# A change to a kernel

A Trainium2 kernel in Tile for eight cores. Each change is traced through the code before it is run; then its result is given, and at the end why.

## The inputs

From the reference program:

~~~python
D_MODEL = 4096
BATCH = 1
SEQ = 256
DEPTH = 1
CTX_LEN = 256
GRID_W = 64
MIX_WIDTH = D_MODEL
RET_WIDTH = MIX_WIDTH // 2
CONV_WIDTH = MIX_WIDTH - RET_WIDTH
RET_HEADS = 8
RET_HEAD_DIM = RET_WIDTH // RET_HEADS
RET_CHUNK = 128
CONV_KERNEL = 31
ROPE_BASE = 10000.0
NORM_EPS = 1e-6
IN_COLS = 4 * RET_WIDTH + 3 * CONV_WIDTH
kernel_name = "hymba_retention_conformer_dit_block"
_drawn_inputs = setup_float32
def setup_float32(seed: int = 0) -> dict:
    key = jax.random.key(0)
    ks = jax.random.split(key, 18)
    f32 = jnp.float32
    nrm = lambda k, s: jax.random.normal(k, s, f32)
    base_decay = jnp.log1p(-(2.0 ** (-5.0 - jnp.arange(RET_HEADS, dtype=f32))))
    return {
        "x": nrm(ks[0], (BATCH, SEQ, D_MODEL)),
        "c": nrm(ks[1], (BATCH, D_MODEL)),
        "ctx": nrm(ks[2], (BATCH, CTX_LEN, D_MODEL)),
        "c_ctx": nrm(ks[3], (D_MODEL,)),
        "ada_w": nrm(ks[4], (DEPTH, D_MODEL, 3 * D_MODEL)) * (0.5 * D_MODEL ** -0.5),
        "ada_b": 0.01 * nrm(ks[5], (DEPTH, 3 * D_MODEL)),
        "pre_norm_g": 1.0 + 0.05 * nrm(ks[6], (DEPTH, D_MODEL)),
        "post_norm_g": 1.0 + 0.05 * nrm(ks[7], (DEPTH, D_MODEL)),
        "w_in": nrm(ks[8], (DEPTH, D_MODEL, IN_COLS)) * (D_MODEL ** -0.5),
        "ret_log_decay_fwd": base_decay[None, :] * (1.0 + 0.1 * nrm(ks[9], (DEPTH, RET_HEADS))),
        "ret_log_decay_bwd": base_decay[None, :] * (1.0 + 0.1 * nrm(ks[10], (DEPTH, RET_HEADS))),
        "ret_gn_g": 1.0 + 0.05 * nrm(ks[11], (DEPTH, RET_WIDTH)),
        "conv_dw_w": nrm(ks[12], (DEPTH, CONV_KERNEL, CONV_WIDTH)) * (CONV_KERNEL ** -0.5),
        "conv_dw_b": 0.01 * nrm(ks[13], (DEPTH, CONV_WIDTH)),
        "conv_ln_g": 1.0 + 0.05 * nrm(ks[14], (DEPTH, CONV_WIDTH)),
        "conv_ln_b": 0.01 * nrm(ks[15], (DEPTH, CONV_WIDTH)),
        "w_out": nrm(ks[16], (DEPTH, MIX_WIDTH, D_MODEL)) * (MIX_WIDTH ** -0.5),
    }
def setup_float32(seed=0):
    import zlib
    import numpy as np
    out = dict(_drawn_inputs(seed))
    spreads = {}
    factors = {'ada_b': 4.012,
     'post_norm_g': 3.779,
     'ret_gn_g': 4.552,
     'conv_dw_b': 8.0,
     'conv_ln_g': 6.079,
     'conv_ln_b': 61.407}
    for name, (base, spread) in spreads.items():
        noise = np.random.default_rng([zlib.crc32(name.encode()), seed]).standard_normal(out[name].shape)
        drawn = base * np.exp(spread * noise) if base else spread * noise
        out[name] = __import__('jax').numpy.asarray(drawn.astype(out[name].dtype))
    for name, factor in factors.items():
        out[name] = (out[name] * factor).astype(out[name].dtype)
    return out
def setup_inputs():
    return {k: jnp.asarray(v).astype(jnp.bfloat16) for k, v in setup_float32(0).items()}
~~~

## The kernel

This version passes the check below.

~~~python
import math
import ml_dtypes
import numpy as np
from concourse import bass, mybir
from concourse.libnrt import PhysicalAddress, get_dma_mask_from_physical, logical_to_physical_core_id
F32 = mybir.dt.float32
BF16 = mybir.dt.bfloat16
Alu = mybir.AluOpType
Act = mybir.ActivationFunctionType
EPS = 1e-6
GROUPS = [list(range(8))]
S8 = ("core_a", "core_b", "hbm")
C_COS, C_SIN = 0, 512
C_N = 1024
C1_N = 136
C0_SELV, C0_SEL4, C0_SEL32 = 0, 2, 6
C0_N = 10
def input_shard_spec():
    return {
        "ret_log_decay_fwd": (None, S8),
        "ret_log_decay_bwd": (None, S8),
        "ret_gn_g": (None, S8),
        "conv_dw_w": (None, None, S8),
        "conv_dw_b": (None, S8),
        "conv_ln_g": (None, S8),
        "conv_ln_b": (None, S8),
        "c": (None, S8),
        "c_ctx": (S8,),
        "ada_w": (None, S8, None),
        "w_out": (None, None, S8),
        "post_norm_g": (None, S8),
    }
def _const_tables():
    z = np.zeros((128, C0_N), np.float32)
    z[0:32, C0_SELV] = 1.0
    z[32:64, C0_SELV + 1] = 1.0
    for R in range(8):
        for g in range(2):
            z[2 * R + g, C0_SEL4 + g] = 1.0
        for j in range(4):
            z[4 * R + j, C0_SEL32 + j] = 1.0 / 2048
    inv = (10000.0 ** (-np.arange(64, dtype=np.float32) / 64)).astype(np.float32)
    ang = inv[:, None] * np.concatenate([np.arange(4), np.arange(64)]).astype(np.float32)[None, :]
    cs, sn = np.cos(ang), np.sin(ang)
    t = np.concatenate([np.concatenate([cs, cs], 0), np.concatenate([sn, -sn], 0)], 1)
    return z.astype(ml_dtypes.bfloat16), t.astype(ml_dtypes.bfloat16)
def kernel(tc, ins, outs):
    from contextlib import ExitStack
    with ExitStack() as es:
        _body(tc, ins, outs, es)
def _body(tc, ins, outs, es):
    nc = tc.nc
    ve, ac, pe, gp, sy = nc.vector, nc.scalar, nc.tensor, nc.gpsimd, nc.sync
    out = outs[0]
    x = ins["x"][0].rearrange("(t p) (c r n) -> t p c r n", p=128, c=4, r=8)
    ctx = ins["ctx"][0].rearrange("(t p) (c r n) -> t p c r n", p=128, c=4, r=8)
    ada_w = ins["ada_w"][0].rearrange("(kt p) n -> p kt n", p=128)
    ada_b = ins["ada_b"][0]
    w_in = ins["w_in"][0].rearrange("(kt p) n -> p kt n", p=128)
    w_out = ins["w_out"][0].rearrange("(kt p) n -> p kt n", p=128)
    crow = ins["c"][0].rearrange("(r f) -> r f", f=128)
    ccrow = ins["c_ctx"].rearrange("(r f) -> r f", f=128)
    c0t, c1t = _const_tables()
    c0_d = nc.inline_tensor(c0t, name="consts_a")
    c1_d = nc.inline_tensor(c1t, name="consts_b")
    P = lambda name, bufs=1: es.enter_context(tc.tile_pool(name=name, bufs=bufs))
    pp = P("persist")
    blkp = P("blkp", 19)
    hp = P("hp", 4)
    ep = P("ep", 2)
    tmp = P("tmp", 2)
    latep = P("latep", 4)
    psA = es.enter_context(tc.psum_pool(name="psA", bufs=5))
    psB = es.enter_context(tc.psum_pool(name="psB", bufs=3))
    def T(shape, dt, name):
        return pp.tile(shape, dt, name=name)
    def L(shape, dt, name):
        return latep.tile(shape, dt, name=name, tag="l2k")
    def psb(shape, dt, name):
        return psB.tile(shape, dt, name=name, tag="psB")
    cst0 = T([128, C0_N], BF16, "cst0")
    v2 = T([8, 128], BF16, "v2")
    vb = T([12, 128], BF16, "vb")
    ac.dma_start(v2[0:4, :], crow)
    ac.dma_start(v2[4:8, :], ccrow)
    DEPTH = 4
    issued, gates = [], []
    def after(ld, ins):
        tc.add_manual_dep(ld.ins, ins.ins.name,
                          mybir.DependencyInfo(mybir.DependencyClass.Sync, mybir.DependencyReason.DATA))
    def bulk(ld):
        if len(issued) >= DEPTH:
            after(ld, issued[-DEPTH])
        for g in gates:
            after(ld, g[0])
            g[1] -= 1
        gates[:] = [g for g in gates if g[1]]
        issued.append(ld)
    def hold(i, n=DEPTH):
        gates.append([i, n])
    def blk_halves(view):
        t = blkp.tile([128, 2048], BF16, name="blk", tag="blk")
        a = view.shape[1]
        v = t[:].rearrange("p (a b) -> p a b", a=a)
        def load(i, eng=sy):
            s = slice(i * a // 2, (i + 1) * a // 2)
            ld = eng.dma_start(v[:, s], view[:, s])
            bulk(ld)
            return ld
        return v, load
    def blk(view):
        v, load = blk_halves(view)
        load(0)
        load(1)
        return v
    def ada_view(c, t, h):
        base = 4096 * t + 1024 * c + 512 * h
        return ada_w[:, :, base:base + 512]
    def load_ada(c, t, h):
        return blk(ada_view(c, t, h))
    def w_view(j, kb):
        return w_in[:, 8 * kb:8 * kb + 8, bass.ds(pid[0] * 256 + 2048 * j, 256)]
    def load_w(j, kb):
        W[j, kb] = blk(w_view(j, kb))
    W, ada, pid = {}, {}, []
    xs = T([128, 4, 512], BF16, "xs")
    def load_x(src, g0):
        for t in range(1 if g0 else 2):
            load_xt(src, g0, t)
    def load_xt(src, g0, t):
        return sy.dma_start(xs[:, g0 + t, :].rearrange("p (c r n) -> p c r n", c=4, r=1), src[t][:, :, bass.ds(pid[0], 1), :])
    def load_x1():
        after(load_xt(ctx, 2, 1), x_gate[0])
    x_gate = [None]
    ada[0] = {}
    ada[0][0, 0] = load_ada(0, 0, 0)
    ada[0][0, 1], load_a = blk_halves(ada_view(0, 0, 1))
    load_a(0, ac)
    ac.dma_start(cst0[:], c0_d[:, :])
    pid.append(sy.partition_id())
    load_x(x, 0)
    load_a(1)
    pgr = T([1, 512], BF16, "pgr")
    lgr = T([1, 2], BF16, "lgr")
    ada[0][1, 0] = load_ada(0, 1, 0)
    brow = ada_b.rearrange("(t c r f) -> t c r f", t=3, c=4, r=8)
    for t in range(2):
        sy.dma_start(vb[4 * t:4 + 4 * t, :].rearrange("c (r f) -> c r f", r=1), brow[t][:, bass.ds(pid[0], 1), :])
    sy.dma_start(vb[8:12, :].rearrange("c (r f) -> c r f", r=1),
                 ins["pre_norm_g"][0].rearrange("(c r f) -> c r f", c=4, r=8)[:, bass.ds(pid[0], 1), :])
    sy.dma_start(pgr[:], ins["post_norm_g"][:, :])
    ada[0][1, 1] = load_ada(0, 1, 1)
    sy.dma_start(lgr[:, 0:1], ins["ret_log_decay_fwd"][:, :])
    ORD0 = (4, 1, 2, 5, 6, 3, 0)
    ORD = (1, 2, 4, 5, 6, 3, 0)
    load_w(4, 0)
    sy.dma_start(lgr[:, 1:2], ins["ret_log_decay_bwd"][:, :])
    cst = T([128, C_N], BF16, "cst")
    cst1 = T([128, C1_N], BF16, "cst1")
    v3 = T([128, 256], BF16, "v3")
    pgs = T([128, 512], BF16, "pgs")
    Gg = T([128, 512], BF16, "Gg")
    D = T([128, 256], F32, "D")
    gp.iota(D[:], [[1, 256]], base=0, channel_multiplier=-1, allow_small_or_imprecise_dtypes=True)
    identb = T([128, 128], BF16, "identb")
    identF = T([128, 128], F32, "identF")
    ident, identf = identb[:], identF[:]
    selv = cst0[:, C0_SELV:C0_SELV + 2]
    cosT = cst[:, C_COS:C_COS + 512]
    sinT = cst[:, C_SIN:C_SIN + 512]
    H = [hp.tile([128, 8, 512], BF16, name="H", tag="h") for _ in range(4)]
    G = [T([128, 256], BF16, f"G{c}") for c in range(4)]
    sG2 = [T([128, 128], F32, f"sG2{v}") for v in range(2)]
    rowz = T([128, 131], BF16, "rowz")
    for t in sG2 + G:
        ve.memset(t[:], 0.0)
    cc_cm = tc.collective(replica_groups=GROUPS, sems=14,
                          shared_outs=[g[0:16, :] for g in sG2] + [g[0:64, :] for g in G] + [h[:] for h in H])
    cc = cc_cm.__enter__()
    s_h = [cc.sems[0:2], cc.sems[11:13], cc.sems[2:4], (cc.sems[4], cc.sems[13])]
    s_ss = cc.sems[5:7]
    s_a = cc.sems[7:11]
    ms = tc.manual_schedule(engines={mybir.EngineType.PE})
    ms.__enter__()
    ms2 = tc.manual_schedule(engines={mybir.EngineType.DVE, mybir.EngineType.Activation})
    ms2.__enter__()
    ve.tensor_single_scalar(ident, D[:, 0:128], 0.0, Alu.is_equal)
    ve.tensor_single_scalar(identf, D[:, 0:128], 0.0, Alu.is_equal)
    pv = psb([128, 8], BF16, "pv")
    pe.transpose(pv[:], v2[:], ident[0:8, 0:8])
    csM = T([128, 4, 32], BF16, "csM")
    ve.memset(csM[:], 0.0)
    ac.activation(csM[:, :, 0:2], pv[:].rearrange("p (v k) -> p k v", v=2), Act.Silu)
    bT = T([128, 12], F32, "bT")
    def bias_t():
        pvb = psb([128, 12], BF16, "pvb")
        x_gate[0] = pe.transpose(pvb[:], vb[:], ident[0:12, 0:12])
        ve.tensor_copy(bT[:], pvb[:])
        ve.tensor_scalar_add(bT[:, 4:8], bT[:, 4:8], 1.0)
    cf = T([128, C0_N], F32, "cf")
    ve.tensor_copy(cf[:], cst0[:])
    mhalf = T([128, 2], F32, "mhalf")
    ve.memset(mhalf[:], -0.5)
    epst = T([128, 1], F32, "epst")
    ve.memset(epst[:], EPS)
    onesw = T([128, 512], BF16, "onesw")
    ve.memset(onesw[:], 1.0)
    ones = onesw[:, 0:128]
    for t in (v3, Gg, rowz):
        ve.memset(t[:], 0.0)
    ve.memset(rowz[:, 3:4], 1.0)
    onesf = T([128, 128], F32, "onesf")
    ve.memset(onesf[:], 1.0)
    def stats(v):
        ss = tmp.tile([128, 2], F32, name="ss", tag="ss")
        for g in range(2):
            junk = tmp.tile([128, 512], BF16, name="junk", tag="qb")
            ac.activation(junk[:], xs[:, 2 * v + g, :], Act.Square, accum_out=ss[:, g:g + 1])
        pst2 = psb([2, 128], F32, "pst2")
        pe.matmul(pst2[:], lhsT=ss[:], rhs=identf, start=True, stop=True)
        sr2 = tmp.tile([2, 128], F32, name="sr2", tag="sr2")
        st = ac.copy(sr2[:], pst2[:])
        inc = cc.remote_dma_broadcast_einops(sG2[v][0:16, :], sr2[:], remote_sem=s_ss[v], repeat="R p f -> S (R p) f")
        cc.wait_inc(s_ss[v], inc, acquire=[sG2[v][0:16, :]])
        return st
    warm_ps = psA.tile([128, 512], F32, name="warm_ps", tag="psA")
    def pe_busy(n, wide=128):
        for _ in range(n):
            pe.matmul(warm_ps[:, 0:wide], lhsT=ones, rhs=onesw[:, 0:wide], start=True, stop=True)
    stats(0)
    warm = T([128, 1], F32, "warm")
    ac.activation(warm[:], epst[:], Act.Sqrt)
    last_e = [None]
    Es = {}
    def ada_mm(c, part=None):
        if not part:
            Es[c] = ep.tile([128, 8, 2, 128], BF16, name="E", tag="E")
        E = Es[c]
        for n, (t, h) in enumerate(((0, 0), (0, 1), (1, 0), (1, 1))):
            if part is not None and n // 2 != part:
                continue
            ps = psb([128, 4, 128], F32, "psada") if n < 2 or part else psA.tile([128, 4, 128], F32, name="psada", tag="psA")
            for k in range(4):
                pe.matmul(ps[32 * k:32 * k + 32, :, :], lhsT=csM[:, k, :], rhs=ada[c][t, h][:, k, :],
                          start=True, stop=True, tile_position=(0, 32 * k))
            if h == 0:
                ac.copy(E[:, 0:4, t, :], ps[:])
            else:
                last_e[0] = ve.tensor_copy(E[:, 4:8, t, :], ps[:])
        if part == 0:
            return
        inc = 0
        Ev = E[:].rearrange("p s t q -> p s (t q)")
        for v in range(2):
            inc += cc.remote_dma_broadcast_einops(G[c][32 * v:32 * v + 32, :], Ev[v::32], remote_sem=s_a[c],
                                                  rearrange="R j S f -> S (R j) f")
        cc.wait_inc(s_a[c], inc, acquire=[G[c][0:64, :]])
    xT = T([128, 4, 512], BF16, "xT")
    def x_norm(v):
        p4 = psb([128, 2], F32, "p4")
        pe.matmul(p4[:], lhsT=sG2[v][:], rhs=cf[:, C0_SEL4:C0_SEL4 + 2], start=True, stop=True)
        rs4 = tmp.tile([128, 2], F32, name="rs4", tag="rs4")
        ac.activation(rs4[:], p4[:], Act.Sqrt, bias=epst[:], scale=1.0 / 4096)
        ve.reciprocal(rs4[:], rs4[:])
        for g in range(2):
            ve.tensor_scalar_mul(xs[:, 2 * v + g, :], xs[:, 2 * v + g, :], rs4[:, g:g + 1])
    def x_transpose(v):
        ps = psb([128, 4, 256], BF16, "pstr")
        for c in range(4):
            for g in range(2):
                pe.transpose(ps[:, c, 128 * g:128 * g + 128], xs[:, 2 * v + g, 128 * c:128 * c + 128], ident)
        ve.tensor_copy(xT[:, 0, 256 * v:256 * v + 256], ps[:, 0, :])
        ac.copy(xT[:, 1:4, 256 * v:256 * v + 256], ps[:, 1:4, :])
    def fold(c):
        ps = psb([128, 2, 2], F32, "psfold")
        for t in range(2):
            pe.matmul(ps[:, t, :], lhsT=G[c][:, 128 * t:128 * t + 128], rhs=selv, start=True, stop=True)
        AS = T([128, 2, 2], F32, f"AS{c}")
        ve.tensor_scalar(AS[:, 1, :], ps[:, 1, :], bT[:, 4 + c:5 + c], bT[:, 8 + c:9 + c], Alu.add, Alu.mult)
        ve.tensor_scalar_add(AS[:, 0, :], ps[:, 0, :], bT[:, c:c + 1])
        hl = tmp.tile([128, 512], BF16, name="hl", tag="hl")
        def mod(v):
            s = slice(256 * v, 256 * v + 256)
            return ve.tensor_scalar(hl[:, s], xT[:, c, s], AS[:, 1, v:v + 1], AS[:, 0, v:v + 1], Alu.mult, Alu.add)
        def send(v):
            sm = s_h[c][v]
            s = slice(256 * v, 256 * v + 256)
            inc = cc.remote_dma_broadcast_einops(H[c][:, :, s], hl[:, s], remote_sem=sm, repeat="R p f -> S p R f")
            cc.wait_inc(sm, inc, acquire=[H[c][:, :, s]])
        if c:
            mod(0)
            send(0)
            mod(1)
            send(1)
        return mod, send
    acc = {g: T([128, 512], F32, f"acc{g}") for g in (0, 1, 2, 3, 4, 5, 6, "kc", "vc")}
    def proj(g, kb, mid=None):
        j = {"kc": 1, "vc": 2}.get(g, g)
        c0 = 256 if g in ("kc", "vc") else 0
        ps = psA.tile([128, 512], F32, name="psp", tag="psA")
        wt, ht = W[j, kb], H[kb]
        for h in range(2):
            if h and mid:
                mid()
            o = ps[:, 256 * h:256 * h + 256]
            for k in range(8):
                if j in (2, 3):
                    pe.matmul(o, lhsT=ht[:, k, c0 + 128 * h:c0 + 128 * h + 128], rhs=wt[:, k, :], start=k == 0, stop=k == 7)
                else:
                    pe.matmul(o, lhsT=wt[:, k, 128 * h:128 * h + 128], rhs=ht[:, k, c0:c0 + 256], start=k == 0, stop=k == 7)
        return ps
    GORD0 = (4, 1, 2, 5, "kc", "vc", 6, 3, 0)
    GORD = (1, 2, "kc", "vc", 4, 5, 6, 3, 0)
    W[ORD0[1], 0], load_a = blk_halves(w_view(ORD0[1], 0))
    load_x(ctx, 2)
    load_a(0)
    ada_mm(0, 0)
    x_norm(0)
    ada_mm(0, 1)
    bias_t()
    load_x1()
    x_transpose(0)
    pe_busy(7)
    hold(last_e[0], 1)
    load_a(1)
    mod, send = fold(0)
    hold(mod(0), 1)
    load_w(ORD0[2], 0)
    send(0)
    def tables_a():
        pv3 = psb([128, 2, 128], BF16, "pv3")
        for b in range(2):
            pe.transpose(pv3[:, b, :], v3[:, 128 * b:128 * (b + 1)], ident)
        ve.tensor_copy(v3T[:], pv3[:, :, 0:35])
        ve.memset(wch[:], 0.0)
        ve.tensor_scalar_mul(wch[:, :, 0:31], v3T[:, :, 0:31], 0.5)
    v3T = T([128, 2, 35], F32, "v3T")
    wch = T([128, 2, 32], BF16, "wch")
    lgf = T([128, 2], F32, "lgf")
    mask = T([128, 4, 256], F32, "mask")
    ln16 = T([128, 1], F32, "ln16")
    bfb = T([128, 2], F32, "bfb")
    nlgb = T([128, 1], F32, "nlgb")
    ve.memset(ln16[:], -math.log(16.0))
    D2 = T([128, 256], F32, "D2")
    gp.iota(D2[:], [[-1, 256]], base=0, channel_multiplier=1, allow_small_or_imprecise_dtypes=True)
    mt = lambda jt, n: xs[:, 2 * jt + n // 2, 256 * (n % 2):256 * (n % 2) + 256]
    def mask_dist(jt):
        ve.tensor_scalar(mt(jt, 0), D[:], -128.0 * jt, 0.0, Alu.add, Alu.max)
        ve.tensor_scalar(mt(jt, 1), D2[:], 128.0 * jt, 0.0, Alu.add, Alu.max)
        ve.tensor_scalar_add(mt(jt, 2), D[:], -128.0 * jt)
        ve.tensor_scalar(mt(jt, 3), D[:], 128.0 * jt, 1.0 / 16.0, Alu.not_equal, Alu.mult)
        if jt == 0:
            ve.tensor_scalar(bfb[:], lgf[:], 256.0, -math.log(16.0), Alu.mult, Alu.add)
            ve.tensor_scalar_mul(nlgb[:], lgf[:, 1:2], -1.0)
    me = {}
    def mask_exp(jt):
        ac.activation(mask[:, jt], mt(jt, 0), Act.Exp, bias=ln16[:], scale=lgf[:, 0:1])
        ac.activation(mask[:, 2 + jt], mt(jt, 2), Act.Exp, bias=bfb[:, 0:1], scale=lgf[:, 0:1])
        for n, (src, b, sc) in enumerate(((1, ln16[:], lgf[:, 1:2]), (2, bfb[:, 1:2], nlgb[:]))):
            me[jt, n] = tmp.tile([128, 256], F32, name="me", tag="t1k")
            ac.activation(me[jt, n][:], mt(jt, src), Act.Exp, bias=b, scale=sc)
    def mask_sum(jt):
        ve.tensor_tensor(mask[:, jt], mask[:, jt], me[jt, 0][:], Alu.add)
        ve.tensor_tensor(mask[:, jt], mask[:, jt], mt(jt, 3), Alu.subtract)
        ve.tensor_tensor(mask[:, 2 + jt], mask[:, 2 + jt], me[jt, 1][:], Alu.add)
    dg = T([128, 2, 32, 32], BF16, "dg")
    w4 = T([128, 2, 4, 8], BF16, "w4")
    id32 = T([128, 32], BF16, "id32")
    def spread_taps():
        for j in range(4):
            q = slice(32 * j, 32 * j + 32)
            gp.tensor_copy(id32[q, :], ident[q, q])
            for B in range(4):
                gp.tensor_copy(w4[q, :, B, :], wch[32 * B:32 * B + 32, :, j::4])
    small = []
    def load_small():
        if small:
            o, i = small.pop(0)
            after(sy.dma_start(o, i), issued[-DEPTH])
    def spread_tables():
        for n in range(2):
            for h, v in ((0, cst1[:, 68 * n:68 * n + 4].unsqueeze(2)), (1, cst1[:, 68 * n + 4:68 * n + 68].unsqueeze(1))):
                ac.copy(cst[:, 512 * n + 256 * h:512 * n + 256 * h + 256].rearrange("p (a b) -> p a b", a=4),
                               v.to_broadcast([128, 4, 64]))
    def build_dg(b, i):
        s = slice(16 * i, 16 * i + 16)
        ve.tensor_tensor(dg[:, b, s], w4[:, b].rearrange("p B m -> p (B m)")[:, s].unsqueeze(2).to_broadcast([128, 16, 32]),
                         id32[:].unsqueeze(1).to_broadcast([128, 16, 32]), Alu.mult)
    def store(g, kb, ps):
        if kb == 0:
            ac.copy(acc[g][:], ps[:])
        else:
            ve.tensor_tensor(acc[g][:], ps[:], acc[g][:], Alu.add)
    plg = psA.tile([128, 2], F32, name="plg", tag="psA")
    pe.matmul(plg[:], lhsT=ones[0:1, :], rhs=lgr[:], start=True, stop=True)
    ve.tensor_copy(lgf[:], plg[:])
    pgp = psA.tile([128, 512], F32, name="pgp", tag="psA")
    pe.matmul(pgp[:], lhsT=ones[0:1, :], rhs=pgr[:], start=True, stop=True)
    pe_busy(4, 512)
    hold(stats(1), 1)
    load_w(ORD0[3], 0)
    for kb in range(3):
        for i, g in enumerate(GORD if kb else GORD0):
            if i == 0:
                if kb == 0:
                    small += [(v3[0:31, :], ins["conv_dw_w"][0]),
                              (v3[31:32, :], ins["conv_dw_b"][:, :]),
                              (v3[32:33, :], ins["conv_ln_g"][:, :]),
                              (v3[33:34, :], ins["conv_ln_b"][:, :]),
                              (v3[34:35, :], ins["ret_gn_g"][:, :]),
                              (Gg[32:33, :], ada_b[bass.ds(pid[0] * 512 + 8192, 512)].unsqueeze(0)),
                              (cst1[:], c1_d[:, :])]
                ada[kb + 1] = {}
                for t, h in ((0, 0), (0, 1), (1, 0), (1, 1)):
                    ada[kb + 1][t, h] = load_ada(kb + 1, t, h)
                    load_small()
                for j in (ORD[2:] if kb else ORD0[4:]):
                    load_w(j, kb)
                    load_small()
                for j in (ORD[:2] if kb < 2 else (4, 5)):
                    load_w(j, kb + 1)
            store(g, kb, proj(g, kb, (lambda: x_norm(1)) if kb == 0 and i == 1 else None))
            if kb == 0 and i == 1:
                x_transpose(1)
                mod(1)
                send(1)
            if kb == 0 and i in (4, 5):
                ada_mm(1, i - 4)
            if kb and i == 3:
                ada_mm(kb + 1)
            if kb == 0 and i == 0:
                ac.copy(pgs[:], pgp[:])
            if i == (6 if kb == 0 else 5):
                fold(kb + 1)
            if kb == 0 and i == 7:
                tables_a()
            if kb == 0 and i > 6:
                mask_dist(i - 7)
            if kb == 1 and i == 0:
                mask_exp(0)
            if kb == 1 and i == 1:
                mask_sum(0)
            if kb == 1 and i == 4:
                mask_exp(1)
            if kb == 1 and i == 6:
                mask_sum(1)
            if kb == 1 and i == 0:
                spread_taps()
            if kb == 1 and i == 4:
                spread_tables()
            if kb == 1 and i > 6:
                build_dg(0, i - 7)
            if kb == 2 and i < 2:
                build_dg(1, i)
    ms2.__exit__(None, None, None)
    for j in (6, 3, 0, 1, 2):
        load_w(j, 3)
    wo = {}
    def load_wo(b):
        wo[b] = blk(w_out[:, 4 * b:4 * b + 4, :])
    cc_cm.__exit__(None, None, None)
    stG = T([128, 128], F32, "stG")
    ve.memset(stG[:], 0.0)
    Mc = hp.tile([128, 8, 512], BF16, name="Mc", tag="h")
    Mr = hp.tile([128, 8, 2, 256], BF16, name="Mr", tag="h")
    cc_cm = tc.collective(replica_groups=GROUPS, sems=6, shared_outs=[stG[0:32, :], Gg[0:32, :], Mc[:], Mr[:]])
    cc = cc_cm.__enter__()
    def fin(g, mid=None):
        return proj(g, 3, mid)
    psa = fin(4)
    ve.tensor_tensor(acc[4][:], psa[:], acc[4][:], Alu.add)
    psb_ = fin(5)
    ve.tensor_tensor(acc[5][:], psb_[:], acc[5][:], Alu.add)
    ac.activation(acc[5][:], acc[5][:], Act.Tanh, scale=0.5)
    up = T([128, 2, 288], BF16, "up")
    ve.memset(up[:, :, 0:16], 0.0)
    ve.memset(up[:, :, 270:288], 0.0)
    for b in (0, 1):
        s = slice(256 * b, 256 * b + 256)
        ve.scalar_tensor_tensor(up[:, b, 15:271], acc[5][:, s], 1.0, acc[4][:, s], Alu.add, Alu.mult)
    for b in range(4, 7):
        load_wo(b)
    wo[7], load_a = blk_halves(w_out[:, 28:32, :])
    load_a(0)
    gblk = {}
    def load_gate(b):
        gblk[b] = blk(ada_w[:, :, 8192 + 512 * b:8192 + 512 * b + 512])
    ms3 = tc.manual_schedule(engines={mybir.EngineType.DVE, mybir.EngineType.Activation, mybir.EngineType.Pool})
    ms3.__enter__()
    h2 = lambda t: t[:].rearrange("p (h t) -> p h t", h=2)
    half = lambda b: slice(256 * b, 256 * b + 256)
    u4 = T([128, 2, 4, 288], BF16, "u4")
    for n, (j, B) in enumerate((j, B) for j in range(4) for B in range(4)):
        o, i = u4[32 * j:32 * j + 32, :, B, 0:284], up[32 * B:32 * B + 32, :, j:j + 284]
        if n in (1, 6, 11):
            ac.copy(o, i)
        elif n in (3, 8, 13):
            gp.tensor_copy(o, i)
        else:
            ve.tensor_copy(o, i)
    yc = L([128, 2, 512], BF16, "yc")
    ps6 = fin(6)
    sgc = acc[6]
    ps3 = fin(3)
    sgr = acc[3]
    ve.tensor_tensor(sgc[:], ps6[:], sgc[:], Alu.add)
    for b in range(2):
        pc = psA.tile([128, 256], F32, name="pc", tag="psA")
        for m in range(8):
            for B in range(4):
                pe.matmul(pc[32 * B:32 * B + 32, :], lhsT=dg[:, b, 8 * B + m, :], rhs=u4[:, b, B, 4 * m:4 * m + 256],
                          start=m == 0, stop=m == 7, tile_position=(0, 32 * B))
        if b == 0:
            ve.tensor_tensor(sgr[:], ps3[:], sgr[:], Alu.add)
        ac.activation(yc[:, 0, half(b)], pc[:], Act.Identity, bias=v3T[:, b, 31:32])
        ve.tensor_tensor(yc[:, 1, half(b)], yc[:, 0, half(b)], yc[:, 0, half(b)], Alu.mult)
    st1 = T([4, 128], F32, "st1")
    def row_sums():
        pst = psb([128, 128], F32, "pst")
        for w in range(2):
            for tt in range(2):
                j = 2 * w + tt
                for b in range(2):
                    pe.matmul(pst[:], lhsT=rowz[:, 3 - j:131 - j], rhs=yc[:, w, 256 * b + 128 * tt:256 * b + 128 * tt + 128],
                              start=j + b == 0, stop=j + b == 4)
        hold(ac.copy(st1[:], pst[0:4, :]))
        inc = cc.remote_dma_broadcast_einops(stG[0:32, :], st1[:], remote_sem=cc.sems[0], repeat="R p f -> S (R p) f")
        cc.wait_inc(cc.sems[0], inc, acquire=[stG[0:32, :]])
    ps0 = fin(0, row_sums)
    load_a(1)
    for b in range(5):
        load_gate(b)
    gblk[5], load_a = blk_halves(ada_w[:, :, 8192 + 512 * 5:8192 + 512 * 6])
    load_a(0)
    ac.activation(sgc[:], sgc[:], Act.Silu)
    ac.activation(sgr[:], sgr[:], Act.Silu)
    kT = T([128, 2, 512], BF16, "kT")
    vv = T([128, 2, 512], BF16, "vv")
    qT = T([128, 2, 256], BF16, "qT")
    def rope_a(ps, a):
        qb = tmp.tile([128, 512], BF16, name="qb", tag="qr")
        ve.tensor_tensor(qb[:], ps[:], a[:], Alu.add)
        return qb
    def rope_cos(qb, tag="qb"):
        t1 = tmp.tile([128, 512], BF16, name="t1", tag=tag)
        ve.tensor_tensor(t1[:], qb[:], cosT, Alu.mult)
        return t1
    def rope_rot(qb, eng):
        t2 = tmp.tile([128, 512], BF16, name="t2", tag="qb" if eng is ve else "qr2")
        for o in (0, 64):
            eng.tensor_tensor(t2[o:o + 64, :], qb[64 - o:128 - o, :], sinT[64 - o:128 - o, :], Alu.mult)
            yield t2
    def rope_sin(qb, t1, dst):
        for t2 in rope_rot(qb, ve):
            pass
        ve.tensor_tensor(dst, h2(t1), h2(t2), Alu.add)
    Eg = [ep.tile([128, 8, 256], BF16, name="Eg", tag="E") for _ in range(2)]
    def gate_mm(b):
        psg = psA.tile([128, 512], F32, name="psg", tag="psA") if b in (1, 3, 7) else psb([128, 512], F32, "psg")
        for k in range(4):
            pe.matmul(psg[32 * k:32 * k + 32, :], lhsT=csM[:, k, :], rhs=gblk[b][:, k, :],
                      start=True, stop=True, tile_position=(0, 32 * k))
        for i in range(2):
            (ve.tensor_copy if b > 3 and b % 2 else ac.copy)(Eg[i][:, b, :], psg[:, 256 * i:256 * i + 256])
    qq = rope_a(ps0, acc[0])
    t1q = rope_cos(qq)
    def meanvar(p, name, gap=None):
        mv = T([128, 2, 2], F32, name + "mv")
        var = T([128, 2], F32, name + "var")
        ve.tensor_copy(mv[:], p[:])
        ve.tensor_tensor(var[:], mv[:, 0, :], mv[:, 0, :], Alu.mult)
        ve.tensor_tensor(var[:], mv[:, 1, :], var[:], Alu.subtract)
        ve.tensor_scalar(var[:], var[:], 0.0, EPS, Alu.max, Alu.add)
        gp.tensor_tensor(mv[:, 1, :], var[:], mhalf[:], Alu.pow)
        res = gap() if gap else None
        ve.tensor_tensor(mv[:, 0, :], mv[:, 0, :], mv[:, 1, :], Alu.mult)
        dia = L([128, 2, 2, 2, 128], BF16, name + "dia")
        mvb = T([128, 2, 2], BF16, name + "mvb")
        ve.tensor_copy(mvb[:], mv[:])
        mvl = T([128, 2, 2], F32, name + "mvl")
        ve.tensor_tensor(mvl[:], mv[:], mvb[:], Alu.subtract)
        rep = psb([128, 2, 256], F32, name + "rep")
        mv_gn[0] = mv, mvl
        return dia, rep, res
    mv_gn = [None]
    def replicate(dia, rep, mv, tt):
        for e in range(2):
            for w in range(2):
                ve.tensor_scalar_mul(dia[:, tt, e, w, :], ident, mv[e][:, 1 - w, tt:tt + 1])
            pe.matmul(rep[:, :, 128 * tt:128 * tt + 128], lhsT=ones, rhs=dia[:, tt, e], start=e == 0, stop=e == 1)
    pstc = psb([128, 2, 2], F32, "pstc")
    def token_stats():
        pe.matmul(pstc[:].rearrange("p w t -> p (w t)"), lhsT=stG[:], rhs=cf[:, C0_SEL32:C0_SEL32 + 4], start=True, stop=True)
    ps1 = fin(1, token_stats)
    dia, rep, _ = meanvar(pstc, "ln", lambda: rope_sin(qq, t1q, qT[:]))
    qk = rope_a(ps1, acc[1])
    rot_k = rope_rot(qk, gp)
    next(rot_k)
    def ln_rows():
        for tt in range(2):
            replicate(dia, rep, mv_gn[0], tt)
    pskc = fin("kc")
    psv = fin(2, ln_rows)
    t1k = rope_cos(qk, "qr2")
    t2k = next(rot_k)
    gp.tensor_tensor(kT[:, :, 0:256], h2(t1k), h2(t2k), Alu.add)
    z = h2(acc[4])
    mixc = T([128, 512], BF16, "mixc")
    for b in range(2):
        ve.tensor_tensor(z[:, b], yc[:, 0, half(b)], rep[:, 0, :], Alu.mult)
    for b in range(2):
        ve.tensor_tensor(z[:, b], z[:, b], rep[:, 1, :], Alu.subtract)
        last = ac.activation(z[:, b], z[:, b], Act.Silu, bias=v3T[:, b, 33:34], scale=v3T[:, b, 32:33])
    ac.activation(warm[:], epst[:], Act.Sqrt)
    ve.tensor_tensor(kT[:, :, 256:512], h2(pskc), h2(acc["kc"]), Alu.add)
    for b in range(2):
        ve.tensor_tensor(mixc[:, half(b)], z[:, b], sgc[:, half(b)], Alu.mult)
        sm = cc.sems[(1, 5)[b]]
        inc = cc.remote_dma_broadcast_einops(Mc[:, :, half(b)], mixc[:, half(b)], remote_sem=sm, repeat="R p f -> S p R f")
        cc.wait_inc(sm, inc, acquire=[Mc[:, :, half(b)]])
    hold(last)
    load_a(1)
    load_gate(6)
    load_wo(0)
    load_gate(7)
    for b in range(1, 4):
        load_wo(b)
    xr = {}
    def load_x(tt, h):
        return blk(ins["x"][0, 128 * tt:128 * tt + 128, 2048 * h:2048 * h + 2048].rearrange("p (a b) -> p a b", a=4))
    xr[0] = [load_x(0, h) for h in range(2)]
    ve.tensor_tensor(vv[:, 0], psv[:], acc[2][:], Alu.add)
    psvc = fin("vc")
    PT = L([128, 4, 256], BF16, "PT")
    ve.tensor_tensor(vv[:, 1], psvc[:], acc["vc"][:], Alu.add)
    for jh in (1, 0):
        ps = psA.tile([128, 512], F32, name="pss", tag="psA")
        for j2 in range(2):
            jt = 2 * jh + j2
            for h in range(2):
                pe.matmul(ps[:, 256 * j2:256 * j2 + 256], lhsT=kT[:, h, 128 * jt:128 * jt + 128], rhs=qT[:, h, :],
                          start=h == 0, stop=h == 1)
        ve.tensor_tensor(PT[:, 2 * jh:2 * jh + 2, :], ps[:].rearrange("p (j t) -> p j t", j=2), mask[:, 2 * jh:2 * jh + 2, :], Alu.mult)
    for b in range(4):
        gate_mm(b)
    ms3.__exit__(None, None, None)
    pr = psA.tile([128, 2, 256], F32, name="pret", tag="psA")
    for tt in range(2):
        for jt in range(4):
            pe.matmul(pr[:, tt, :], lhsT=PT[:, jt, 128 * tt:128 * tt + 128], rhs=vv[:, jt // 2, 256 * (jt % 2):256 * (jt % 2) + 256],
                      start=jt == 0, stop=jt == 3)
    st6 = T([128, 2, 6], F32, "st6")
    mvr = T([128, 2, 2], F32, "mvr")
    rsr = T([128, 2], F32, "rsr")
    u = L([128, 2, 256], F32, "u")
    mx = T([128, 2, 256], BF16, "mx")
    for tt in range(2):
        ve.bn_stats(st6[:, tt, :], pr[:, tt, :])
    for tt in range(2):
        ve.bn_aggr(mvr[:, tt, :], st6[:, tt, :])
    ac.activation(rsr[:], mvr[:, :, 1], Act.Sqrt, bias=epst[:])
    for tt in range(2):
        ve.scalar_tensor_tensor(u[:, tt, :], pr[:, tt, :], mvr[:, tt, 0:1], sgr[:, 256 * tt:256 * tt + 256], Alu.subtract, Alu.mult)
    ve.reciprocal(rsr[:], rsr[:])
    for tt in range(2):
        ve.tensor_scalar_mul(mx[:, tt, :], u[:, tt, :], rsr[:, tt:tt + 1])
    halves = (slice(0, 256), slice(256, 512))
    py = [[psA.tile([128, 256], F32, name="py", tag="psA") for _ in range(2)] for _ in range(2)]
    def oproj(half, tt, rs=range(8), order=None, cols=(0, 1)):
        for R, b in order or [(R, b) for R in rs for b in range(2)]:
            w = wo[(4 if half == 0 else 0) + R // 2]
            m = Mc[:, R, 256 * b + 128 * tt:256 * b + 128 * tt + 128] if half == 0 else Mr[:, R, tt, 128 * b:128 * b + 128]
            for n in cols:
                i = pe.matmul(py[tt][n][:], lhsT=m, rhs=w[:, 2 * (R % 2) + b, halves[n]],
                          start=half == 0 and R + b == 0, stop=half == 1 and R == 7 and b == 1)
        return i
    mixr = T([128, 2, 2, 128], BF16, "mixr")
    def ret_out(tt):
        pT = psb([128, 2, 128], BF16, "pT")
        for b in range(2):
            pe.transpose(pT[:, b, :], mx[:, tt, 128 * b:128 * b + 128], ident)
        ve.tensor_scalar_mul(mixr[:, tt, 0, :], pT[:, 0, :], v3T[:, 0, 34:35])
        ac.activation(mixr[:, tt, 1, :], pT[:, 1, :], Act.Identity, scale=v3T[:, 1, 34:35])
        sm = cc.sems[2 if tt == 0 else 4]
        inc = cc.remote_dma_broadcast_einops(Mr[:, :, tt, :], mixr[:, tt].rearrange("p b t -> p (b t)"), remote_sem=sm, repeat="R p f -> S p R f")
        cc.wait_inc(sm, inc, acquire=[Mr[:, :, tt, :]])
    oproj(0, 0, order=[(R, 0) for R in range(8)] + [(R, 1) for R in range(2)])
    ret_out(0)
    ret_out(1)
    F = [hp.tile([128, 8, 512], BF16, name="F", tag="h") for _ in range(2)]
    for f in F:
        gp.memset(f[:], 0.0)
    oproj(0, 0, order=[(R, 1) for R in range(2, 8)])
    oproj(0, 1)
    oproj(1, 0, range(2))
    for b in range(4, 8):
        gate_mm(b)
    oproj(1, 1, range(1))
    inc = 0
    for i in range(2):
        inc += cc.remote_dma_broadcast_einops(Gg[0:32, 256 * i:256 * i + 256], Eg[i][0::32], remote_sem=cc.sems[3],
                                              rearrange="R j S f -> S (R j) f")
    cc.wait_inc(cc.sems[3], inc, acquire=[Gg[0:32, :]])
    cc_cm.__exit__(None, None, None)
    sG = [T([8, 128], F32, f"sG{tt}") for tt in range(2)]
    cc_cm = tc.collective(replica_groups=GROUPS, sems=4, shared_outs=[f[:] for f in F] + [s[:] for s in sG])
    cc = cc_cm.__enter__()
    gpr = acc["kc"]
    on8c = T([8, 1], F32, "on8c")
    ve.memset(on8c[:], 1.0)
    ssy, rr = {}, {}
    yb = [T([128, 512], BF16, f"yb{tt}") for tt in range(2)]
    def row_stats(tt, n):
        p = py[tt][n]
        s = halves[n]
        sq = tmp.tile([128, 512], BF16, name="sq", tag="qb")
        ssy.setdefault(tt, []).append(T([128, 1], F32, f"ssy{tt}_{n}"))
        ac.activation(sq[:, s], p[:], Act.Square, accum_out=ssy[tt][-1][:])
        ve.tensor_tensor(yb[tt][:, s], p[:], gpr[:, s], Alu.mult)
    def row_send(tt):
        pt = psb([1, 128], F32, "pt")
        for n, t in enumerate(ssy[tt]):
            pe.matmul(pt[:], lhsT=t[:], rhs=identf, start=n == 0, stop=n == len(ssy[tt]) - 1)
        sr = T([1, 128], F32, f"sr{tt}")
        cp = ac.copy(sr[:], pt[:])
        inc = cc.remote_dma_broadcast_einops(sG[tt][:], sr[:], remote_sem=cc.sems[2 * tt], repeat="R p f -> S (R p) f")
        cc.wait_inc(cc.sems[2 * tt], inc, acquire=[sG[tt][:]])
        return cp
    def row_rs(tt):
        pt2 = psb([128, 1], F32, "pt2")
        pe.matmul(pt2[:], lhsT=sG[tt][:], rhs=on8c[:], start=True, stop=True)
        rr[tt] = T([128, 1], F32, f"rr{tt}")
        ac.activation(rr[tt][:], pt2[:], Act.Sqrt, bias=epst[:], scale=1.0 / 4096)
        ve.reciprocal(rr[tt][:], rr[tt][:])
    def send_home(tt):
        sm = cc.sems[2 * tt + 1]
        for arm in tc.SwitchCoreId([mybir.EngineType.Pool], n=512):
            me = arm.logical % 8
            phys = [logical_to_physical_core_id(arm.logical - me + r, arm.node_id_4, trn_type="TRN2") for r in range(8)]
            masks = [get_dma_mask_from_physical(p, phys[0]) for p in phys]
            home = PhysicalAddress.from_phys(phys[0])
            if me == 0:
                gp.tensor_copy(F[tt][:, 0, :], yb[tt][:])
                cc.wait_inc(sm, sum(bin(m).count("1") for m in masks[1:]), acquire=[F[tt][:]])
            else:
                cc.remote_dma(F[tt][:, me, :], yb[tt][:], remote_sem=sm, pid=home.pnc, routing_id=home.rid, dma_engine_mask=masks[me])
    def out_dve(tt, rs):
        for R in rs:
            ve.scalar_tensor_tensor(F[tt][:, R, :], F[tt][:, R, :], rr[tt][:], xr[tt][R // 4][:, R % 4, :], Alu.mult, Alu.add)
    dg = {}
    def diag(tt):
        dg[tt] = [T([128, 128], BF16, f"dg{tt}_{i}") for i in range(2)]
        ve.tensor_scalar_mul(dg[tt][0][:], ident, rr[tt][:])
        ve.scalar_tensor_tensor(dg[tt][1][:], ident, rr[tt][:], dg[tt][0][:], Alu.mult, Alu.subtract)
    def out_pe(tt, rs):
        for R in rs:
            ps = psb([128, 512], F32, "po")
            pe.matmul(ps[:], lhsT=ident, rhs=xr[tt][R // 4][:, R % 4, :], start=True, stop=False)
            for i in range(2):
                pe.matmul(ps[:], lhsT=dg[tt][i][:], rhs=F[tt][:, R, :], start=False, stop=i == 1)
            ac.copy(F[tt][:, R, :], ps[:])
    def store_out(tt, parts):
        with tc.If(pid[0] == 0):
            for a, b in parts:
                sy.dma_start(out[0, 128 * tt:128 * tt + 128, 512 * a:512 * b].rearrange("p (r f) -> p r f", f=512), F[tt][:, a:b, :])
    last = [(R, b) for R in range(8) for b in range(2)]
    oproj(1, 0, range(2, 4))
    oproj(1, 1, range(1, 2))
    oproj(1, 0, range(4, 6))
    psg2 = psb([128, 512], F32, "psg2")
    pe.matmul(psg2[:], lhsT=ones, rhs=Gg[:], start=True, stop=True)
    ve.tensor_tensor(gpr[:], psg2[:], pgs[:], Alu.mult)
    for n in range(2):
        oproj(1, 0, order=last[12:], cols=(n,))
        row_stats(0, n)
    oproj(1, 1, order=last[4:6])
    send_home(0)
    sr0 = row_send(0)
    gate1 = oproj(1, 1, order=last[6:11])
    row_rs(0)
    out_dve(0, (0,))
    gates.append([gate1, 2])
    xr[1] = [load_x(1, 0)]
    for n in range(2):
        oproj(1, 1, order=last[11:], cols=(n,))
        row_stats(1, n)
    send_home(1)
    sr1 = row_send(1)
    gates.append([sr1, 2])
    xr[1].append(load_x(1, 1))
    diag(0)
    out_pe(0, (4, 5, 6))
    out_dve(0, (1, 2, 3, 7))
    store_out(0, ((0, 2), (4, 6), (2, 4), (6, 8)))
    row_rs(1)
    diag(1)
    out_pe(1, (4, 5, 6, 7))
    out_dve(1, range(4))
    store_out(1, ((0, 1), (4, 5), (1, 2), (5, 6), (2, 4), (6, 8)))
    cc_cm.__exit__(None, None, None)
    ms.__exit__(None, None, None)
~~~

## The check

Each version is built for the chip and then run in the instruction-level simulator with its race detector on. The run must end, and the outputs must be finite and agree with the reference within bounds. A version can fail by a data race, a semaphore race, a deadlock, NaN or inf, wrong values, a read of memory that it has not written, or a refusal by the build. The simulator fills memory that was never written with NaN and refuses most reads of bytes that still belong to an earlier tile. Tile gives a tile its slot at its first write; tiles of one tag take their slots in the order in which the code first writes them, while other ready work may be reordered; a deadlock over slots is found when the kernel is built.

## Change 1, to the kernel above

~~~diff
--- before.py
+++ after.py
@@ -688,7 +688,7 @@
     oproj(0, 0, order=[(R, 0) for R in range(8)] + [(R, 1) for R in range(2)])
     ret_out(0)
     ret_out(1)
-    F = [hp.tile([128, 8, 512], BF16, name="F", tag="h") for _ in range(2)]
+    F = [hp.tile([128, 8, 516], BF16, name="F", tag="h") for _ in range(2)]
     for f in F:
         gp.memset(f[:], 0.0)
     oproj(0, 0, order=[(R, 1) for R in range(2, 8)])
@@ -703,51 +703,41 @@
                                               rearrange="R j S f -> S (R j) f")
     cc.wait_inc(cc.sems[3], inc, acquire=[Gg[0:32, :]])
     cc_cm.__exit__(None, None, None)
-    sG = [T([8, 128], F32, f"sG{tt}") for tt in range(2)]
-    cc_cm = tc.collective(replica_groups=GROUPS, sems=4, shared_outs=[f[:] for f in F] + [s[:] for s in sG])
+    cc_cm = tc.collective(replica_groups=GROUPS, sems=2, shared_outs=[f[:] for f in F])
     cc = cc_cm.__enter__()
     gpr = acc["kc"]
-    on8c = T([8, 1], F32, "on8c")
-    ve.memset(on8c[:], 1.0)
-    ssy, rr = {}, {}
-    yb = [T([128, 512], BF16, f"yb{tt}") for tt in range(2)]
+    rr = {}
+    yb = [T([128, 516], BF16, f"yb{tt}") for tt in range(2)]
     def row_stats(tt, n):
         p = py[tt][n]
         s = halves[n]
         sq = tmp.tile([128, 512], BF16, name="sq", tag="qb")
-        ssy.setdefault(tt, []).append(T([128, 1], F32, f"ssy{tt}_{n}"))
-        ac.activation(sq[:, s], p[:], Act.Square, accum_out=ssy[tt][-1][:])
-        ve.tensor_tensor(yb[tt][:, s], p[:], gpr[:, s], Alu.mult)
-    def row_send(tt):
-        pt = psb([1, 128], F32, "pt")
-        for n, t in enumerate(ssy[tt]):
-            pe.matmul(pt[:], lhsT=t[:], rhs=identf, start=n == 0, stop=n == len(ssy[tt]) - 1)
-        sr = T([1, 128], F32, f"sr{tt}")
-        cp = ac.copy(sr[:], pt[:])
-        inc = cc.remote_dma_broadcast_einops(sG[tt][:], sr[:], remote_sem=cc.sems[2 * tt], repeat="R p f -> S (R p) f")
-        cc.wait_inc(cc.sems[2 * tt], inc, acquire=[sG[tt][:]])
-        return cp
+        ac.activation(sq[:, s], p[:], Act.Square, accum_out=yb[tt][:, 512 + 2 * n:514 + 2 * n].bitcast(F32))
+        return ve.tensor_tensor(yb[tt][:, s], p[:], gpr[:, s], Alu.mult)
     def row_rs(tt):
-        pt2 = psb([128, 1], F32, "pt2")
-        pe.matmul(pt2[:], lhsT=sG[tt][:], rhs=on8c[:], start=True, stop=True)
         rr[tt] = T([128, 1], F32, f"rr{tt}")
-        ac.activation(rr[tt][:], pt2[:], Act.Sqrt, bias=epst[:], scale=1.0 / 4096)
+        junk = T([128, 8, 2], F32, f"ssj{tt}")
+        ac.activation(junk[:], F[tt][:, :, 512:516].bitcast(F32), Act.Identity, accum_out=rr[tt][:])
+        ac.activation(rr[tt][:], rr[tt][:], Act.Sqrt, bias=epst[:], scale=1.0 / 4096)
         ve.reciprocal(rr[tt][:], rr[tt][:])
     def send_home(tt):
-        sm = cc.sems[2 * tt + 1]
+        sm = cc.sems[tt]
         for arm in tc.SwitchCoreId([mybir.EngineType.Pool], n=512):
             me = arm.logical % 8
             phys = [logical_to_physical_core_id(arm.logical - me + r, arm.node_id_4, trn_type="TRN2") for r in range(8)]
             masks = [get_dma_mask_from_physical(p, phys[0]) for p in phys]
             home = PhysicalAddress.from_phys(phys[0])
             if me == 0:
-                gp.tensor_copy(F[tt][:, 0, :], yb[tt][:])
+                if tt == 0:
+                    cc.wait_entry_barrier(synchronizes=[F[0][:], F[1][:]])
+                gp.tensor_copy(F[tt][:, 0, 512:516].bitcast(F32), yb[tt][:, 512:516].bitcast(F32))
+                gp.tensor_copy(F[tt][:, 0, 0:512], yb[tt][:, 0:512])
                 cc.wait_inc(sm, sum(bin(m).count("1") for m in masks[1:]), acquire=[F[tt][:]])
             else:
                 cc.remote_dma(F[tt][:, me, :], yb[tt][:], remote_sem=sm, pid=home.pnc, routing_id=home.rid, dma_engine_mask=masks[me])
     def out_dve(tt, rs):
         for R in rs:
-            ve.scalar_tensor_tensor(F[tt][:, R, :], F[tt][:, R, :], rr[tt][:], xr[tt][R // 4][:, R % 4, :], Alu.mult, Alu.add)
+            ve.scalar_tensor_tensor(F[tt][:, R, 0:512], F[tt][:, R, 0:512], rr[tt][:], xr[tt][R // 4][:, R % 4, :], Alu.mult, Alu.add)
     dg = {}
     def diag(tt):
         dg[tt] = [T([128, 128], BF16, f"dg{tt}_{i}") for i in range(2)]
@@ -758,12 +748,12 @@
             ps = psb([128, 512], F32, "po")
             pe.matmul(ps[:], lhsT=ident, rhs=xr[tt][R // 4][:, R % 4, :], start=True, stop=False)
             for i in range(2):
-                pe.matmul(ps[:], lhsT=dg[tt][i][:], rhs=F[tt][:, R, :], start=False, stop=i == 1)
-            ac.copy(F[tt][:, R, :], ps[:])
+                pe.matmul(ps[:], lhsT=dg[tt][i][:], rhs=F[tt][:, R, 0:512], start=False, stop=i == 1)
+            ac.copy(F[tt][:, R, 0:512], ps[:])
     def store_out(tt, parts):
         with tc.If(pid[0] == 0):
             for a, b in parts:
-                sy.dma_start(out[0, 128 * tt:128 * tt + 128, 512 * a:512 * b].rearrange("p (r f) -> p r f", f=512), F[tt][:, a:b, :])
+                sy.dma_start(out[0, 128 * tt:128 * tt + 128, 512 * a:512 * b].rearrange("p (r f) -> p r f", f=512), F[tt][:, a:b, 0:512])
     last = [(R, b) for R in range(8) for b in range(2)]
     oproj(1, 0, range(2, 4))
     oproj(1, 1, range(1, 2))
@@ -774,24 +764,23 @@
     for n in range(2):
         oproj(1, 0, order=last[12:], cols=(n,))
         row_stats(0, n)
-    oproj(1, 1, order=last[4:6])
     send_home(0)
-    sr0 = row_send(0)
-    gate1 = oproj(1, 1, order=last[6:11])
-    row_rs(0)
-    out_dve(0, (0,))
+    gate1 = oproj(1, 1, order=last[4:9])
     gates.append([gate1, 2])
     xr[1] = [load_x(1, 0)]
-    for n in range(2):
-        oproj(1, 1, order=last[11:], cols=(n,))
-        row_stats(1, n)
+    oproj(1, 1, order=last[9:11])
+    oproj(1, 1, order=last[11:], cols=(0,))
+    row_stats(1, 0)
+    oproj(1, 1, order=last[11:], cols=(1,))
+    row_rs(0)
+    sent = row_stats(1, 1)
     send_home(1)
-    sr1 = row_send(1)
-    gates.append([sr1, 2])
+    gates.append([sent, 2])
     xr[1].append(load_x(1, 1))
+    out_dve(0, (0, 1))
     diag(0)
-    out_pe(0, (4, 5, 6))
-    out_dve(0, (1, 2, 3, 7))
+    out_pe(0, (4, 5, 6, 7))
+    out_dve(0, (2, 3))
     store_out(0, ((0, 2), (4, 6), (2, 4), (6, 8)))
     row_rs(1)
     diag(1)
~~~

### Trace

1. Hunks in order.
 - `F`: shape [128, 8, 512] becomes [128, 8, 516], tag "h".
 - Second hunk: `sG`, `on8c`, `ssy` and `row_send` go. `sems` falls from 4 to 2. `yb` grows to 516 columns. The sums of squares land in `yb[:, 512:516]` seen as F32. `row_rs` sums F's tails. `send_home` uses `cc.sems[tt]`, adds `wait_entry_barrier` and splits the local copy.
 - `out_dve`, `out_pe` and `store_out` slice 0:512.
 - Tail: `oproj(1, 1, ...)` is cut differently, `row_rs(0)` moves before `row_stats(1, 1)`, the second gate becomes `sent`, and rows are redivided between DVE and PE.

2. Space. An F tile is 8*516*2 = 8256 bytes per partition against 8192. Four "h" slots grow by 256 bytes. `yb` adds 8 bytes each and `junk` 64 each, while `sG` (512 each), `sr` (512 each) and `on8c` leave. The sum falls even before any padding; padding of the "h" slots cannot be formed from the printed lines, but growth is small.

3. Slots of "h". The order is H0..H3, Mc, Mr, F0, F1. Mc and Mr replace H0 and H1; the F tiles need two more, H2 and H3. H3's last reader is `fin("vc")`, well before the memsets. `gp.memset(f[:], 0.0)` covers all 516 columns, so the tails start as zero on every core.

4. Are the F32 views aligned? `yb[:, 512 + 2 * n:514 + 2 * n]` starts at byte 1024 (n=0) or 1028 (n=1), each a multiple of 4, and becomes [128, 1]. In F, row R's tail starts at 1032R + 1024: 1024, 4120 for R=3, 8248 for R=7, all multiples of 4. The Trainium skill's SBUF page asks only for a start at a multiple of the element size. The row step of 516 bf16 is 258 F32, a whole number. The bitcast view is [128, 8, 2], matching `junk`.

5. Who writes the tails before they are read? `row_stats(tt, 0)` writes 512:514 and `row_stats(tt, 1)` writes 514:516; the two halves fill 0:512. So all 516 columns are written before `send_home(tt)` reads `yb[tt][:]`. In F on core 0, row 0's tail comes from the F32 copy, and rows 1..7 arrive by `cc.remote_dma(F[tt][:, me, :], yb[tt][:], ...)`, 516 columns on both sides.

6. Values. The old sum was all cores' `ssy` over both n. The new one adds 8 rows times 2 F32 values through `Act.Identity` with `accum_out`, which sums the fp32 results along the free dims; then Sqrt with scale 1/4096, bias eps, reciprocal. The same 4096 columns are counted. The accumulator and its destination are F32, so no precision is dropped.

7. What do cores 1..7 compute? Their F stays zero, so `rr` is 1/sqrt(1e-6) = 1000. `out_dve` gives 0*1000 + x, and `diag` stays finite. `store_out` runs under `pid[0] == 0`, so these values do not leave.

8. Could bits be lost or a NaN appear? The low half of an F32 sum, read as bf16, may be a NaN pattern. On Pool the tail is copied as F32 by `gp.tensor_copy(F[tt][:, 0, 512:516].bitcast(F32), ...)` and only 0:512 as bf16. The remote copies do carry the tail under a bf16 dtype, but source and destination dtypes match, so there is no cast and bytes move. Arithmetic uses either 0:512 or the F32 view. Whether the simulator examines DMA data for NaN is not stated; this remains a small doubt.

9. Semaphores. `sems=2` allocates indices 0 and 1; `send_home(0)` uses 0, `send_home(1)` uses 1. Each gets only the seven senders, and core 0 waits for the sum of their mask bits. The removed `wait_inc` on `sG` covered only `sG`, which has no reader now. No semaphore is shared by two streams.

10. Entry barrier. With `row_send` gone, core 0 sends nothing remotely in this collective; the added `cc.wait_entry_barrier(synchronizes=[F[0][:], F[1][:]])` stands on Pool before its first local copy. Senders keep `cc.remote_dma`, as the previous `send_home(0)` did before any other collective operation. Does the trace of arm 0 alter what the other arms emit? The builder's inside is not printed, so nothing is concluded from it. Core 0 waits for entry by all, and no printed line makes another core's entry wait for core 0's Pool copy: no cycle.

11. PE order. For tt=1: `range(1)` gives entries 0..1, `range(1, 2)` gives 2..3, then 4..8, 9..10, and 11..15 per column. All 16 appear once per column, with the stop at R=7, b=1. No PE instruction before `send_home(1)` needs `rr`, so `row_rs(0)` moved earlier stalls only ACT until F[0] arrives. That arrival depends on the other cores' `yb[0]`, whose writes precede it on their ACT and VectorE queues: no circular wait.

12. Gates and blocks. The last 20 "blk" tiles are wo4-7, eight gates, wo0-3, xr0 twice and xr1 twice. The 19th needs the slot of a weight last read by `fin("vc")`; the 20th needs one of the finished wo4-7 or gates. `gates.append([sent, 2])` uses the returned DVE instruction, consumed by the two half loads. Nothing before `sent` reads `xr[1]`, so no loop arises.

13. Output rows. tt=0: DVE 0, 1, 2, 3 and PE 4..7, all eight once; tt=1 is unchanged. The in-place writes to 0:512 do not touch the tails. `row_rs` precedes them through `rr`. PSUM tag "psB" rotates three banks with one more `po`, each evacuated by `ac.copy`.

14. Weighing. No printed line leads to a certain fault. The riskiest new access is `F[tt][:, :, 512:516].bitcast(F32)`, closed by the full-width remote copy, the F32 local copy and `acquire=[F[tt][:]]`. Remaining doubts are the barrier call inside one arm and NaN bit patterns carried in bf16 DMA. The version is expected to pass.

Verdict before the run: it passes the check (chance of passing: 73 in 100).

### Result

The version produced NaN or inf.

~~~text
concourse.bass_interp.WorkerFailure: Worker process crashed during simulation: 2 (exit code 1), 3 (exit code 1), 4 (exit code 1), 6 (exit code 1), 8 (exit code 1)
Worker 2 raised bass_rust.NonfiniteError: yb1_1744 has 2 nan elements, 0.0030281007751937986%
(The other workers' errors are in this exception's `raised`, and on stderr.)
~~~

## Trying a fix

Worker 2 reports 2 NaN elements in yb1_1744, 0.00303 percent. 128 rows of 516 bf16 elements are 66048, and 2 of them give that percentage, so all of yb[1] was read as bf16. Only `cc.remote_dma(F[tt][:, me, :], yb[tt][:], ...)` reads it so. Change 1 put two F32 sums into `yb[tt][:, 512:516]`; the low half of a sum holds arbitrary mantissa bits, and as bf16 these can be a NaN pattern. Step 8 left this as a doubt. The other four workers' errors are not printed; the same read is likely. The send needs a type under which every element is finite: F32 on both sides, for both values of tt. The local copy on core 0 already splits the tail off as F32.

~~~diff
--- before.py
+++ after.py
@@ -735,5 +735,5 @@
                 cc.wait_inc(sm, sum(bin(m).count("1") for m in masks[1:]), acquire=[F[tt][:]])
             else:
-                cc.remote_dma(F[tt][:, me, :], yb[tt][:], remote_sem=sm, pid=home.pnc, routing_id=home.rid, dma_engine_mask=masks[me])
+                cc.remote_dma(F[tt][:, me, :].bitcast(F32), yb[tt][:].bitcast(F32), remote_sem=sm, pid=home.pnc, routing_id=home.rid, dma_engine_mask=masks[me])
     def out_dve(tt, rs):
         for R in rs:
~~~

Each row becomes 258 F32 elements: 256 pairs whose upper bf16 half is finite, hence finite as F32, and the two sums. Bytes, semaphores and space are unchanged, and both starts are multiples of 4. The new risks are that the remote send may not accept a bitcast view of a shared tile, and that a fault behind the NaN, such as one around the entry barrier in one arm, now shows. A pass is more likely than not. Chance of passing: 77 in 100.

The patched version passed the check.

The patched version passed, which confirms that the F32 views are accepted on both sides of the send. It was not run on a chip. The patch only quiets the check: the same 1032 bytes per row move to the same addresses, and order and values are unchanged. It gives up no overlap and no part of the change, and the code shows no other whole-tile bf16 read to mend.

## Why change 1 failed

A view's dtype decides which bit patterns count as NaN. Of the 65536 bf16 patterns 254 are NaNs, so with roughly uniform low bits the 256 lower halves of one tile's sums give about one. Before the change the sums lay in F32 tiles, `ssy` and `sG`, and `yb` held only bf16 products. As F32, a pair takes its exponent from its upper half, so a pair of finite bf16 values is finite.

On a chip only the checker's objection is missing: the Trainium skill's DMA page makes an ordinary DMA a memcpy, with a cast only where dtypes differ or the destination is float32r, and here both sides are bf16.

The trace in hindsight. Step 8 reached the place and let it go. It closed on "bytes move" and left the simulator's view of that read as "a small doubt". The chance was never counted: about one NaN per tile, for two tiles on each of the seven cores that send; core 0 reads its own tail only as F32. Near-certainty followed if such reads are examined. The split Pool copy, which moved the tail as `bitcast(F32)`, treated its dtype as mattering, while the remote send beside it kept `yb[tt][:]` as BF16.

Step 11 also says that `row_rs(0)` "moved earlier stalls only ACT". In the old code it stood before both calls of `row_stats(1, n)`; the change moves it later, past `row_stats(1, 0)`. The function ends with `ve.reciprocal(rr[tt][:], rr[tt][:])`, so VectorE has an instruction waiting on F[0] too. Neither slip played a part in the failure.

To carry over. When fp32 values are packed into a bf16 tile through a bitcast, check every read under the declared dtype that covers the packed columns, whether of the whole tile or of a part, DMA sends included, and count how many low halves can form NaN patterns; reading the whole container as F32, with the bf16 part finite, avoids the alarm.
